# A change to a kernel

A Trainium2 kernel in Tile. Each change is traced through the code before it is run; then its result is given, and at the end why.

## The inputs

From the reference program:

~~~python
D_MODEL = 1024
BATCH = 1
SEQ = 256
DEPTH = 1
CHUNK = 64
GMLP_BLOCK = 128
GMLP_GROUPS = 4
GMLP_WIDTH = D_MODEL
GMLP_GROUP_DIM = GMLP_WIDTH // GMLP_GROUPS
SB_HEADS = 16
SB_HEAD_DIM = 64
SB_WIDTH = SB_HEADS * SB_HEAD_DIM
SB_QBLOCK = 128
D_FF = 2816
N_BRANCHES = 2
D_IN = 2 * GMLP_WIDTH + 3 * SB_WIDTH + N_BRANCHES * D_MODEL
EPS = 1e-6
DEPTH_2 = 2
N_HEADS = 16
HEAD_DIM = D_MODEL // N_HEADS
D_FF_2 = 4 * D_MODEL
N_A_LAYERS = DEPTH_2 // 2
N_B_LAYERS = DEPTH_2 - N_A_LAYERS
MOBA_BLOCK = 256
MOBA_TOPK = 3
MOBA_Q_CHUNK = 16
FOX_Q_BLOCK = 128
RMS_EPS = 1e-6
NEG_INF = -1e30
_drawn_inputs = setup_inputs
def setup_inputs(seed=0):
    out = dict(first_inputs(seed))
    for name, value in second_inputs(seed + 1).items():
        if name != "x":
            out[name + "_2"] = value
    return out
def setup_inputs(seed=0):
    import zlib
    import numpy as np
    out = dict(_drawn_inputs(seed))
    spreads = {}
    factors = {'b_gate': 5.164,
     'gmlp_ln_g': 4.17,
     'gmlp_ln_b': 3.738,
     'ff2_norm': 2.975,
     'attn_norm_2': 8.0,
     'kv_norm_2': 8.0,
     'mlp_norm_2': 3.553,
     'final_norm_2': 2.854}
    for name, (base, spread) in spreads.items():
        noise = np.random.default_rng([zlib.crc32(name.encode()), seed]).standard_normal(out[name].shape)
        drawn = base * np.exp(spread * noise) if base else spread * noise
        out[name] = __import__('jax').numpy.asarray(drawn.astype(out[name].dtype))
    for name, factor in factors.items():
        out[name] = (out[name] * factor).astype(out[name].dtype)
    return out
~~~

## The kernel

This version passes the check below. Parts that the changes do not touch are left out, as marked.

~~~python
from contextlib import ExitStack
import concourse.bass as bass
import concourse.tile as tile
from concourse import mybir
from concourse._compat import with_exitstack
F32 = mybir.dt.float32
F32R = mybir.dt.float32r
BF = mybir.dt.bfloat16
I32 = mybir.dt.int32
AF = mybir.ActivationFunctionType
OP = mybir.AluOpType
AX = mybir.AxisListType
D = 1024
T = 256
DFF = 2816
DFF2 = 4096
EPS = 1e-6
NEG = -1e30
RAW = 6
HI = 5
LO = 4
class Group:
    def __init__(self, ring, srcs, ktiles, xin, tok=False, stagger=0, wide=False):
        self.ring, self.srcs, self.ktiles, self.xin = ring, srcs, ktiles, xin
        self.tok, self.stagger, self.wide = tok, stagger, wide
        self.width = sum(c for _, _, c in srcs)
        self.banks = self.width // (128 if wide else 256)
        self.kph = 1024 // self.width
        self.ps = None
# ... lines 30 to 38 left out
):
    nc = tc.nc
    V, S, PE = nc.vector, nc.scalar, nc.tensor
    consts = ctx.enter_context(tc.tile_pool(name="consts", bufs=1))
    raws = ctx.enter_context(tc.tile_pool(name="raws", bufs=RAW))
    whis = ctx.enter_context(tc.tile_pool(name="whis", bufs=HI))
    wlos = ctx.enter_context(tc.tile_pool(name="wlos", bufs=LO))
    big = ctx.enter_context(tc.tile_pool(name="big", bufs=1))
    tmps = ctx.enter_context(tc.tile_pool(name="tmps", bufs=9))
    smalls = ctx.enter_context(tc.tile_pool(name="smalls", bufs=4))
    psum = ctx.enter_context(tc.tile_pool(name="psum", bufs=4, space=bass.MemoryType.PSUM))
    dram = ctx.enter_context(tc.tile_pool(name="dram", bufs=1, space=bass.MemoryType.DRAM))
    ctx.enter_context(tc.manual_schedule())
    def slot(i, shape, dt=F32, name="slot"):
        return big.tile(shape, dt, name=f"{name}{i}", tag=f"s{i}")
    def temp(dt=F32, name="tmp"):
        return tmps.tile([128, 768], dt, name=name, tag="tmp")
    def bank(ring):
        return psum.tile([128, 512], F32, name=f"ps{ring}", tag=f"ps{ring}")
    def flip(ring):
        return {"A": "B", "B": "A"}[ring]
    def both(ap):
        return ap.rearrange("p a t -> p (a t)")
    def raw32(ap):
        return ap.bitcast(F32)
    def v2(ap):
        return ap.rearrange("p (a b) -> p a b", a=2)
    def bc2(ap):
        return ap[:, None, :].to_broadcast([128, 2, T])
    halves, units, events, before, between = [], [], {}, {}, {}
    def at(u, fn, *a):
        events.setdefault(int(u), []).append((fn, a))
    def pre(u, fn, *a):
        before.setdefault(int(u), []).append((fn, a))
    def mid(u, fn, *a):
        between.setdefault(int(u), []).append((fn, a))
    def add(g):
        g.u0 = len(units)
        hs = []
        for k0 in range(0, g.ktiles, g.kph):
            hs.append(len(halves))
            halves.append((g, k0))
        n = len(hs) - g.stagger
        units.extend((g, [h]) for h in hs[:n])
        if g.stagger:
            units.append((g, hs[n:]))
        g.u1 = len(units) - 1
        return g
    raw_t, hi_t, lo_t = {}, {}, {}
    state = {"hi": 0, "lo": 0, "dma": 0}
    def issue_dma():
# ... lines 90 to 94 left out
        t = raws.tile([128, g.kph, g.width], F32, name="raw", tag="raw")
        raw_t[h] = t
        off = 0
        for i, (ap, c0, cols) in enumerate(g.srcs):
# ... lines 99 to 104 left out
    def split_hi(n):
        while state["hi"] <= min(n, len(halves) - 1):
            h = state["hi"]
            state["hi"] += 1
            hi_t[h] = whis.tile([128, 1024], F32R, name="whi", tag="whi")
            S.activation(hi_t[h], raw_t[h].rearrange("p k c -> p (k c)"), AF.Copy)
    def split_lo(n):
        while state["lo"] <= min(n, len(halves) - 1):
            h = state["lo"]
            state["lo"] += 1
            lo_t[h] = wlos.tile([128, 1024], F32R, name="wlo", tag="wlo")
            V.tensor_sub(lo_t[h], raw_t.pop(h).rearrange("p k c -> p (k c)"), raw32(hi_t[h]))
            issue_dma()
    def unit_mm(u):
# ... lines 119 to 123 left out
        def mm(b, dst, lhsT, rhs, stop):
            PE.matmul(dst, lhsT, rhs, start=not g.started[b], stop=stop, skip_group_check=True)
            g.started[b] = True
        def orders(i):
            return (("hi", "lo") if i % 2 == 0 or u < 4 else ("lo", "hi")) if g.wide else ((0, 1, 2),)
        def ws(h, kl, b, parts=(0, 1, 2), end=True):
            k = halves[h][1] + kl
            last = end and k == g.ktiles - 1
            if g.wide:
# ... lines 133 to 139 left out
                for i in parts if len(parts) == 1 else ():
                    mm(b, g.ps[b][:, T:] if i == 1 else g.ps[b][:, :T], wl if i == 2 else wh,
                       x[:, int(i == 1), :], False)
                return
            for j in range(2):
# ... lines 145 to 151 left out
        def tsm(h, kl, tok, chs, c=slice(0, 512), d=0):
# ... lines 153 to 156 left out
            for w in (hi_t[h], lo_t[h]):
                for ch in chs:
                    col = kl * g.width + ch * 512
                    b = tok * nch + ch + d
                    mm(b, g.ps[b][:, :c.stop - c.start], xh, w[:, col + c.start:col + c.stop], False)
            for ch in chs:
                col = kl * g.width + ch * 512
                b = tok * nch + ch + d
                mm(b, g.ps[b][:, :c.stop - c.start], xl, hi_t[h][:, col + c.start:col + c.stop], last)
        if g.tok:
            nch = g.width // 512
            if len(hs) > 1:
                for b in range(g.banks):
                    n = 1 if b < g.banks - 1 else 2
                    for i in range(n):
                        if i:
                            g.ps.append(bank(flip(g.ring)))
                            g.started.append(False)
                        for h, kl in seq:
                            tsm(h, kl, b // nch, (b % nch,), slice(i * 512 // n, (i + 1) * 512 // n), i)
# ... lines 177 to 180 left out
        elif len(hs) > 1:
            for b in range(g.banks):
                o = orders(u - g.u0 + b)
                for i in o:
                    for h, kl in seq:
# ... lines 186 to 193 left out
        else:
            o = orders(u - g.u0)
            for i in o:
                if u == 1 and i == o[-1]:
# ... lines 198 to 201 left out
    gains0 = tmps.tile([128, 768], F32, name="gains0", tag="tmp")
    V.memset(gains0[:, :128], 0.0)
    jp = consts.tile([128, 128], I32)
    nc.gpsimd.iota(jp, pattern=[[1, 128]], base=0, channel_multiplier=-1)
    ident = consts.tile([128, 128], F32)
    V.tensor_scalar(ident, jp, 0.0, None, op0=OP.is_equal)
    x_in = slot(0, [128, 2, D], name="xin")
    gains = consts.tile([128, 128], F32)
    V.memset(gains, 0.0)
    def rows(ap, r, n, dst=gains, eng=nc.sync):
        eng.dma_start(dst[r:r + n, :128], bass.AP(tensor=ap.tensor, offset=ap.offset, ap=[[128, n], [1, 128]]))
    def load_x(eng, b):
        eng.dma_start(
            x_in[:, :, b * 256:(b + 1) * 256],
            bass.AP(tensor=x.tensor, offset=x.offset + b * 256, ap=[[D, 128], [128 * D, 2], [1, 256]]))
# ... lines 217 to 219 left out
    bs_bc = consts.tile([128, 4, 128], F32)
    w_s = consts.tile([128, 4, 128], F32)
    wf_raw = consts.tile([128, 8, 16], F32)
    bf_col = consts.tile([16, 1], F32)
    def load_consts():
        rows(mix_norm, G_MIX, 8)
        rows(ff2_norm, G_FF2, 8)
        rows(final_norm, G_FIN, 8)
        rows(attn_norm_2, G_AT, 16)
        rows(kv_norm_2, G_KV, 8)
        rows(mlp_norm_2, G_MLP, 16)
        rows(b_gate, G_BG, 16)
        for dst, ap, pat in (
                (w_s, gmlp_w_s, [[128, 128], [128 * 128, 4], [1, 128]]),
                (bs_bc, gmlp_b_s, [[0, 128], [128, 4], [1, 128]]),
                (wf_raw, w_f_2, [[16, 128], [128 * 16, 8], [1, 16]]),
                (bf_col, b_f_2, [[1, 16], [1, 1]])):
            nc.sync.dma_start(dst, bass.AP(tensor=ap.tensor, offset=ap.offset, ap=pat))
    gcol = consts.tile([128, 128], F32)
    gfa = consts.tile([128, 8], F32)
    ones = consts.tile([128, 128], F32)
    V.memset(ones, 1.0)
    eps = consts.tile([128, 1], F32)
    V.memset(eps, EPS)
    one = ones[:, 0:1]
    eps2 = consts.tile([128, 1], F32)
    V.memset(eps2, EPS * EPS)
    xT = consts.tile([128, 8, T], F32)
    identb = consts.tile([128, 128], BF)
    maskS = consts.tile([128, 2, 128], BF)
    maskF = consts.tile([128, 256], BF)
    tri = consts.tile([128, 128], F32R)
    nones = consts.tile([128, 128], F32R)
    dist = consts.tile([128, 384], F32)
    maskA = consts.tile([128, 384], F32)
    wmT = consts.tile([128, 4, 128], F32)
    def late_consts(i):
        if i == 0:
            V.tensor_copy(identb, ident)
            for j in range(2):
                V.tensor_scalar(maskS[:, j, :], jp, 0.0, NEG, op0=OP.is_le, op1=OP.mult)
                V.tensor_scalar(maskF[:, j * 128:(j + 1) * 128], jp, 0.0, NEG, op0=OP.is_gt, op1=OP.mult)
        elif i == 1:
            V.tensor_scalar(tri, jp, 0.0, -1.0, op0=OP.is_le, op1=OP.mult)
            V.tensor_scalar(nones, ones, -1.0, None, op0=OP.mult)
            V.tensor_scalar(dist[:, 256:384], jp, -1.0, None, op0=OP.mult)
            V.tensor_copy(dist[:, 128:256], dist[:, 256:384])
        else:
            V.tensor_scalar(dist[:, 0:128], dist[:, 256:384], 128.0, None, op0=OP.add)
            V.memset(maskA[:, 0:128], 0.0)
            V.tensor_scalar(maskA[:, 128:256], jp, 0.0, NEG, op0=OP.is_gt, op1=OP.mult)
            V.tensor_scalar(maskA[:, 256:384], jp, 0.0, NEG, op0=OP.is_gt, op1=OP.mult)
    def w_s_prep(ring):
        p = bank(ring)
        for g in range(4):
            PE.transpose(p[:, g * 128:(g + 1) * 128], w_s[:, g, :], ident)
        V.tensor_copy(wmT, p.rearrange("p (g t) -> p g t", g=4))
        V.memset(wmT[64:128, :, 0:64], 0.0)
    def hn_tile():
        return [big.tile([128, 8, 2, T], F32R, name="hn", tag="hn")]
    def part(ts, k, i, n=1):
        per = 8 // len(ts) if len(ts) == 1 else 4
        v = ts[k // per][:, k % per:k % per + n, i, :]
        return v if n > 1 else v[:, 0, :]
    def xpair(ts, k):
        per = 8 // len(ts) if len(ts) == 1 else 4
        return ts[k // per][:, k % per]
    def split(hi, lo, src):
        S.activation(hi, src, AF.Copy)
        V.tensor_sub(lo, src, raw32(hi))
    def second(g, p, name="gs"):
        t = v2(temp(name=name)[:, :512])
        for j in range(2):
            S.activation(t[:, j, :], g.ps[2 * p + j][:, T:], AF.Copy)
        return t
    def first(g, p, t):
        for j in range(2):
            V.tensor_add(t[:, j, :], g.ps[2 * p + j][:, :T], t[:, j, :])
    def splits(n0, outs, i):
        for k in (n0, n0 + 1):
            for ts, cols in outs:
                if i == 0:
                    S.activation(part(ts, k, 0), xT[:, k, :], AF.Copy, scale=cols[:, k:k + 1])
                else:
                    V.scalar_tensor_tensor(part(ts, k, 1), xT[:, k, :], cols[:, k:k + 1], raw32(part(ts, k, 0)),
                                           op0=OP.mult, op1=OP.subtract)
    def resid(g, b, alpha, outs):
        xb = xT[:, 2 * b:2 * b + 2, :]
        V.scalar_tensor_tensor(xb, v2(g.ps[b]), alpha, xb, op0=OP.mult, op1=OP.add)
        splits(2 * b, outs, 0)
        splits(2 * b, outs, 1)
    def resid_wide(u, g, p, n0, alpha, outs):
        t = second(g, p, "rs")
        xb = xT[:, n0:n0 + 2, :]
        def add_on():
            V.scalar_tensor_tensor(xb, t, alpha, xb, op0=OP.mult, op1=OP.add)
            for j in range(2):
                V.scalar_tensor_tensor(xb[:, j, :], g.ps[2 * p + j][:, :T], alpha, xb[:, j, :],
                                       op0=OP.mult, op1=OP.add)
        pre(u + 1, add_on)
        mid(u + 1, splits, n0, outs, 0)
        pre(u + 2, splits, n0, outs, 1)
    R = {}
    def squares(half, cols=None):
        sq = []
        for b in (2 * half, 2 * half + 1):
            t = temp(name="sq")
            if cols is None:
                S.activation(v2(t[:, :512]), xT[:, 2 * b:2 * b + 2, :], AF.Square)
            else:
                for j in range(2):
                    k = 2 * b + j
                    S.activation(t[:, j * T:(j + 1) * T], xT[:, k, :], AF.Square, scale=cols[:, k:k + 1])
            sq.append(t[:, :512])
        return sq
    def norm_at(u, ring, two=False, cols=False, fring=None):
        n = 512 if two else T
        gains_of = (None, gcol[:, G_FIN:G_FIN + 8]) if two else (None,)
        def a0():
            R.clear()
            R["acc"] = smalls.tile([128, 2, T], F32, name="acc", tag="acc", bufs=1)
            R["half"] = [squares(0, c) for c in gains_of]
        def a1():
            R["sq"] = [squares(1, c) for c in gains_of]
            for sq in R["half"]:
                V.tensor_add(sq[0], sq[0], sq[1])
        def b(i):
            h, sq = R["half"][i][0], R["sq"][i]
            V.tensor_add(sq[0], sq[0], sq[1])
            V.tensor_add(h, h, sq[0])
            V.tensor_add(R["acc"][:, i, :], h[:, :T], h[:, T:])
        def c():
            p = bank(ring)
            R["p"] = p
            PE.matmul(p[:, :n], ones, both(R["acc"])[:, :n], start=True, stop=True)
            r = smalls.tile([128, T], F32, name="rstd", tag="rstd", bufs=2)
            S.activation(r, p[:, :T], AF.Sqrt, bias=eps, scale=1.0 / D)
            R["r"] = r
        def d():
            r = R["r"]
            V.reciprocal(r, r)
            if not two:
                e(r)
        def d2():
            r = smalls.tile([128, T], F32, name="rstd2", tag="rstd", bufs=2)
            S.activation(r, R["p"][:, :T], AF.Copy, scale=EPS)
            V.tensor_add(r, r, R["p"][:, T:2 * T])
            S.activation(r, r, AF.Sqrt, bias=eps2, scale=1.0 / D)
            V.reciprocal(r, r)
            e(r)
        def d3(ks):
            for k in ks:
                V.scalar_tensor_tensor(xT[:, k, :], xT[:, k, :], gcol[:, G_FIN + k:G_FIN + k + 1], R["r"],
                                       op0=OP.mult, op1=OP.mult)
        def e(r):
            R["bc"] = r
            if cols:
                rq = smalls.tile([128, T], F32, name="rq", tag="rq", bufs=1)
                V.tensor_scalar(rq, r, 0.125, None, op0=OP.mult)
                R["q"] = rq
        def f():
            r = R["bc"]
            p = bank(fring or ring)
            for t in range(2):
                PE.transpose(p[:, t * 128:(t + 1) * 128], r[:, t * 128:(t + 1) * 128], ident)
            rc = smalls.tile([128, 2], F32, name="rcol", tag="rcol", bufs=2)
            V.tensor_copy(rc, p[:, :T].rearrange("p (t c) -> p t c", t=2)[:, :, 0])
            R["col"] = rc
        late = u == 0
        u += 2 * late
        pre(u + 1, a0)
        pre(u + 2, a1)
        mid(u + 2, b, 0)
        if two:
            mid(u + 3, b, 1)
        v = u + 4 if two else u + 3
        at(v, c)
        if two:
            pre(v + 1, d2)
            pre(v + 4, d)
            for i in range(4):
                pre(v + 5 + i, d3, (2 * i, 2 * i + 1))
        else:
            pre(v + 1, d)
        if cols:
            at(v + 3, f)
    def colsof(base, i=0):
        return gcol[:, base + 8 * i:base + 8 * i + 8]
    A, B = "A", "B"
    cur = {}
    def hn_in(k, nt):
        return xpair(cur["hn"], k)
    def fixed_in(name):
        def f(k, nt):
            ts = cur[name]
            assert (id(ts), k) in ready, (name, k)
            return xpair(ts, k)
        return f
    ready = set()
    def hidden(name, slots):
        def mk():
            cur[name] = [slot(i, [128, 4, 2, T], F32R, name=name) for i in slots]
        return mk
    def put_hidden(u, name, nt, src):
        ts = cur[name]
        def lo():
            V.tensor_sub(part(ts, nt, 1, 2), src, raw32(part(ts, nt, 0, 2)))
            ready.update((id(ts), nt + j) for j in range(2))
        S.activation(part(ts, nt, 0, 2), src, AF.Copy)
        pre(u + 1, lo)
    def ffn(ring, name, wg, wu, wd, slots):
        r, lead = ring, None
        for i in range(DFF // 256):
            g = add(Group(r, [(wg, 256 * i, 256), (wu, 256 * i, 256)], 8, hn_in, wide=True))
            if lead is None:
                lead = g
                at(g.u0, hidden(name, slots))
                norm_at(g.u0, flip(r) if g.u0 else r)
            def gate2(g=g):
                g.gate = second(g, 0, "gt")
            def early(g=g):
                first(g, 0, g.gate)
                first(g, 1, g.up)
            def gate1(g=g):
                if g.u0:
                    first(g, 0, g.gate)
                V.tensor_mul(g.gate, g.gate, bc2(R["bc"]))
            def gate0(g=g):
                S.activation(g.gate, g.gate, AF.Silu)
                if g.u0:
                    g.up = second(g, 1, "ut")
            def up2(g=g):
                g.up = second(g, 1, "ut")
            def up1(g=g):
                if g.u0:
                    first(g, 1, g.up)
                V.tensor_mul(g.up, g.up, bc2(R["bc"]))
                V.tensor_mul(g.up, g.up, g.gate)
            def up0(g=g, i=i):
                put_hidden(g.ev + 2, name, 2 * i, g.up)
            g.ev = max(g.u1, lead.u0 + 4 + (lead.u0 == 0))
            if g.u0 == 0:
                at(4, gate2)
                at(4, up2)
                pre(5, early)
            else:
                at(g.ev, gate2)
            pre(g.ev + 1, gate1)
            mid(g.ev + 1, gate0)
            pre(g.ev + 2, up1)
            mid(g.ev + 2, up0)
            r = flip(r)
        return down(r, wd, DFF // 128, fixed_in(name))
    def down(r, w, ktiles, xin, stagger=2):
        return [add(Group((r, flip(r))[i], [(w, 512 * i, 512)], ktiles, xin, stagger=i * stagger, wide=True))
                for i in range(2)]
    at(10, w_s_prep, B)
    for i in range(3):
        at(13 + 2 * i, late_consts, i)
    g1, u1, d1 = ff1_w_gate[0], ff1_w_up[0], ff1_w_down[0]
    ff1 = ffn(A, "ffa", g1, u1, d1, (1, 2, 3, 4, 5, 6))
    def resid_to(gs, alpha, bases, second=(8, 2)):
        outs = []
        def mk():
            cur["hn"] = hn_tile()
            outs.append((cur["hn"], bases[0]()))
        def mk2():
            if len(bases) > 1:
                cur["hn2"] = [slot(i, [128, 4, 2, T], F32R, name="kv") for i in second]
                outs.append((cur["hn2"], bases[1]()))
        at(gs[0].u1, mk)
        at(gs[0].u1, mk2)
        for i in range(4):
            if len(gs) > 1:
                g, p = gs[i // 2], i % 2
                u = g.u1 + p * (1 if g.stagger else 2)
                at(u, lambda u=u, g=g, p=p, i=i: resid_wide(u, g, p, 2 * i, alpha, outs))
            else:
                at(gs[0].u1 + i // 2, lambda i=i: resid(gs[0], i, alpha, outs))
    resid_to(ff1, 0.5, [lambda: colsof(G_MIX)])
    win = w_in[0]
    r = flip(ff1[1].ring)
    gates = []
    for i in range(4):
        gates.append(add(Group(r, [(win, 5120 + i * 512, 512)], 8, hn_in, wide=True)))
        r = flip(r)
    norm_at(gates[0].u0, flip(gates[0].ring), cols=True, fring=gates[0].ring)
    lnp = {}
    def ln_load():
        lnp["t"] = slot(2, [128, 2, D], name="lnp")
        for i, ap in enumerate((gmlp_ln_g, gmlp_ln_b)):
            S.dma_start(lnp["t"][:, i, :], bass.AP(tensor=ap.tensor, offset=ap.offset, ap=[[0, 128], [1, D]]))
    at(gates[0].u0 + 3, ln_load)
    def gate_evac(u, g, q, p):
        i, nt = q // 2, 4 * (q % 2) + 2 * p
        if nt == 0:
            cur["gate", i] = slot((0, 7)[i], [128, 8, T], name="gate")
        t = second(g, p, "gl")
        def g1():
            first(g, p, t)
            V.tensor_mul(t, t, bc2(R["bc"]))
        def g0():
            for j in range(2):
                S.activation(cur["gate", i][:, nt + j, :], t[:, j, :], AF.Sigmoid,
                             bias=gcol[:, G_BG + 8 * i + nt + j:G_BG + 8 * i + nt + j + 1])
        pre(u + 1, g1)
        mid(u + 1, g0)
    for q, g in enumerate(gates):
        for p in range(2):
            u = max(g.u1, gates[0].u0 + 4) + p
            at(u, gate_evac, u, g, q, p)
    gv = add(Group(r, [(win, D, D)], 8, hn_in, tok=True))
    gu = []
    for i in range(2):
        r = flip(r)
        gu.append(add(Group(r, [(win, 512 * i, 512)], 8, hn_in, wide=True)))
    def gv_evac(b):
        if b == 0:
            cur["gv"] = slot(8, [128, 2, D], name="gv")
        t, ch = divmod(b, 2)
        S.activation(cur["gv"][:, t, ch * 512:(ch + 1) * 512], gv.ps[b], AF.Gelu, scale=R["col"][:, t:t + 1])
    def gu_evac(u, b):
        if b == 0:
            cur["u"] = slot(1, [128, 8, T], name="u")
        t = second(gu[b // 2], b % 2, "ul")
        def g1():
            first(gu[b // 2], b % 2, t)
            V.tensor_mul(t, t, bc2(R["bc"]))
        pre(u + 1, g1)
        mid(u + 1, S.activation, cur["u"][:, 2 * b:2 * b + 2, :], t, AF.Gelu)
    def ln_stats():
        mv = smalls.tile([128, 8, 2], F32, name="mv", tag="mv", bufs=1)
        for i in range(8):
            t, g = divmod(i, 4)
            st = smalls.tile([128, 6], F32, name="st", tag="st", bufs=4)
            V.bn_stats(st, cur["gv"][:, t, g * 256:(g + 1) * 256])
            V.bn_aggr(mv[:, i, :], st)
        rs = smalls.tile([128, 8], F32, name="lnr", tag="lnr", bufs=1)
        S.activation(rs, mv[:, :, 1], AF.Sqrt, bias=eps, scale=1.0)
        V.reciprocal(rs, rs)
        lnp["mv"], lnp["rs"] = mv, rs
    def ln_apply(hf, t):
        for g in (2 * hf, 2 * hf + 1):
            i = 4 * t + g
            xg = cur["gv"][:, t, g * 256:(g + 1) * 256]
            V.tensor_scalar(xg, xg, lnp["mv"][:, i, 0:1], lnp["rs"][:, i:i + 1],
                            op0=OP.subtract, op1=OP.mult)
        c = slice(hf * 512, (hf + 1) * 512)
        xt = cur["gv"][:, t, c]
        V.tensor_mul(xt, xt, lnp["t"][:, 0, c])
        V.tensor_add(xt, xt, lnp["t"][:, 1, c])
    SP = r
    def spatial_pe(b):
        p = cur["sp", b] = bank(SP)
        for j in range(2):
            ct = 2 * b + j
            for n in range(2):
                PE.matmul(p[:, (2 * j + n) * 128:(2 * j + n + 1) * 128],
                          cur["gv"][:, n, ct * 128:(ct + 1) * 128], wmT[:, b, :], start=True, stop=True)
    def spatial_evac(u, b):
        if b == 0:
            cur["ya"] = [slot(i, [128, 4, 2, T], F32R, name="ya") for i in (3, 4)]
        t = temp(name="sm")
        V.tensor_add(t[:, :512].rearrange("p (a b) -> p a b", a=4),
                     cur["sp", b].rearrange("p (a b) -> p a b", a=4),
                     bs_bc[:, b, None, :].to_broadcast([128, 4, 128]))
        V.tensor_mul(v2(t[:, :512]), v2(t[:, :512]), cur["u"][:, 2 * b:2 * b + 2, :])
        yh, yl = (part(cur["ya"], 2 * b, i, 2) for i in range(2))
        S.activation(yh, v2(t[:, :512]), AF.Copy)
        mid(u, V.tensor_sub, yl, v2(t[:, :512]), raw32(yh))
    for b in range(4):
        at(gv.u1 + (b + 1) // 2, gv_evac, b)
        at(gu[b // 2].u1 + b % 2, gu_evac, gu[b // 2].u1 + b % 2, b)
    pre(gv.u1 + 4, ln_stats)
    for i in range(4):
        pre(gv.u1 + 5 + i, ln_apply, i // 2, i % 2)
    for b in range(4):
        at(gu[1].u1 + 2 + b, spatial_pe, b)
        pre(gu[1].u1 + 4 + b, spatial_evac, gu[1].u1 + 4 + b, b)
    def qk_evac(u, g, gi, slots):
        qk = slot(slots[gi % 2], [128, 4, 2, T], F32R, name="qk")
        ts = []
        cur.pop(("qk", gi), None)
        for i in range(2):
            t = v2(temp(name="qkt")[:, :512])
            V.tensor_mul(t, v2(g.ps[i]), bc2(R["q"] if i == 0 else R["bc"]))
            S.activation(qk[:, 2 * i], t, AF.Copy)
            ts.append(t)
        def b():
            for i in range(2):
                V.tensor_sub(qk[:, 2 * i + 1], ts[i], raw32(qk[:, 2 * i]))
            cur["qk", gi] = qk
        pre(u + 1, b)
    def v_evac(g, ch, s):
        if ch == 0:
            cur["v"] = slot(s, [128, 2, D], name="v")
        for t in range(2):
            S.activation(cur["v"][:, t, ch * 512:(ch + 1) * 512], g.ps[t], AF.Copy, scale=R["col"][:, t:t + 1])
    def qkv_groups(ring, wq, q0, wk, k0, wv, v0, kin, slots, vslot, wait=0):
        def xin(k, nt):
            return hn_in(k, nt) if nt < 2 else kin(k, nt)
        qs = []
        def qk(gi):
            g = add(Group(ring, [(wq, q0 + 256 * gi, 256), (wk, k0 + 256 * gi, 256)], 8, xin))
            g.ev = max(g.u1, qs[0].u0 + wait + gi if qs else g.u0 + wait)
            at(g.ev, qk_evac, g.ev, g, gi, slots)
            qs.append(g)
        def vg(ch):
            g = add(Group(ring, [(wv, v0 + 512 * ch, 512)], 8, kin, tok=True))
            at(g.u1, v_evac, g, ch, vslot)
            vs.append(g)
# ... lines 631 to 637 left out
        return qs, vs
    def pair_units(qs, vs, step, lag, first=1):
        us = []
        for p in range(8):
            u = max(qs[p // 2].ev + 1, vs[p // 4].u1 + 1 - lag, qs[0].u0 + first)
            if us:
                u = max(u, us[-1] + step)
            us.append(u)
        return us
    def qk_of(p):
        qk = cur["qk", p // 2]
        return [qk[:, i, p % 2, :] for i in range(4)]
    def pv(p, w, hb):
        vv = cur["v"]
        for t, k, c0 in ((0, 0, 0), (1, 0, 128), (1, 1, 256)):
            for h in range(2):
                c = (2 * p + h) * 64
                PE.matmul(hb[t][64 * h:64 * h + 64, 384:512], vv[:, k, c:c + 64],
                          w[:, h * 384 + c0:h * 384 + c0 + 128], start=k == 0, stop=k == t, skip_group_check=True)
    def pv_out(u, p, hb, name):
        ts = cur[name]
        yh, yl = (part(ts, p, i) for i in range(2))
        for t in range(2):
            S.activation(yh[:, t * 128:(t + 1) * 128], hb[t][:, 384:512], AF.Copy)
        def lo():
            for t in range(2):
                V.tensor_sub(yl[:, t * 128:(t + 1) * 128], hb[t][:, 384:512], raw32(yh[:, t * 128:(t + 1) * 128]))
            ready.add((id(ts), p))
        pre(u + 1, lo)
    def scores(banks, c, n, left, right, cl, cr, start):
        for i, j in ((0, 0), (0, 1), (1, 0)):
            for h in range(2):
                rw = slice(64 * h, 64 * h + 64)
                PE.matmul(banks[h][:, c:c + n], left[i][rw, cl:cl + 128], right[j][rw, cr:cr + n],
                          start=start and i + j == 0, stop=i == 1, skip_group_check=True)
    sb = {}
    def stick_1(ring, p):
        qh, ql, kh, kl = qk_of(p)
        hb = [bank(ring), bank(ring)]
        sb[p] = hb
        scores(hb, 0, 256, (kh, kl), (qh, ql), 0, 0, True)
        scores(hb, 256, 128, (kh, kl), (qh, ql), 128, 128, False)
        a = temp(name="za")
        for h in range(2):
            PE.matmul(v2(hb[h])[:, :, 0:128], identb, maskS, start=False, stop=True, skip_group_check=True)
            V.tensor_scalar(a[:, h * 384:h * 384 + 384], hb[h][:, :384], 30.0, None, op0=OP.min)
        sb[p, "a"] = a
    def stick_2(p):
        a = sb[p, "a"]
        S.activation(a, a, AF.Exp)
        S.activation(a, a, AF.Ln, bias=one)
    def stick_2b(p):
        hb = sb[p]
        a = sb[p, "a"]
        for h in range(2):
            ah = a[:, h * 384:h * 384 + 384]
            V.tensor_max(ah, hb[h][:, :384], ah)
        h, l = temp(F32R, name="sph"), temp(F32R, name="spl")
        S.activation(h, a, AF.Copy)
        sb[p, "s"] = (h, l)
    def stick_2c(p):
        h, l = sb[p, "s"]
        V.tensor_sub(l, sb[p, "a"], raw32(h))
# ... lines 701 to 717 left out
    def last_pv(u, name):
        pv(7, sb[7, "w"], sb[7])
        pv_out(u, 7, sb[7], name)
    QR = flip(SP)
# ... lines 722 to 735 left out
    def brA_evac(g, i, b):
        n0 = 4 * i + 2 * b
        ga = cur["gate", 0][:, n0:n0 + 2, :]
        V.tensor_mul(ga, ga, v2(g.ps[b]))
# ... lines 740 to 742 left out
    def brB_evac(banks):
# ... lines 744 to 747 left out
        def lo(i):
            b = banks[i]
            V.tensor_sub(part(mg, 2 * b, 1, 2), ts[i], raw32(part(mg, 2 * b, 0, 2)))
            ready.update((id(mg), 2 * b + j) for j in range(2))
        for i, b in enumerate(banks):
            tv = v2(temp(name="mt")[:, :512])
            V.tensor_mul(tv, cur["gate", 1][:, 2 * b:2 * b + 2, :], v2(brB.ps[b]))
            if i:
                lo(i - 1)
            V.tensor_add(tv, tv, cur["gate", 0][:, 2 * b:2 * b + 2, :])
            S.activation(part(mg, 2 * b, 0, 2), tv, AF.Copy)
            ts.append(tv)
        lo(1)
    at(brB.u1, brB_evac, (0, 1))
    at(brB.u1 + 1, brB_evac, (2, 3))
    wout = down(SP, w_out[0], 8, fixed_in("mg"))
    resid_to(wout, 1.0, [lambda: colsof(G_FF2)])
    ff2 = ffn(flip(wout[1].ring), "ffb", ff2_w_gate[0], ff2_w_up[0], ff2_w_down[0], (5, 6, 7, 8, 0, 1))
    resid_to(ff2, 0.5, [lambda: gfa])
    def soft_1(ring, p, terms, ct=None):
        qh, ql, kh, kl = qk_of(p)
        hb = [bank(ring), bank(ring)]
        sb[p] = hb
        scores(hb, 0, 256, (qh, ql), (kh, kl), 128, 0, True)
        scores(hb, 256, 128, (qh, ql), (kh, kl), 0, 0, False)
        s = temp(name="sc")
        mx = smalls.tile([128, 2, 2], F32, name="mx", tag="mx", bufs=3)
        for h in range(2):
            if ct is not None:
                PE.matmul(hb[h][:, 128:384], identb, maskF, start=False, stop=True, skip_group_check=True)
            ts = terms(2 * p + h)
            for j, (a, b) in enumerate(((0, 256), (256, 384))):
                V.tensor_tensor_reduce(s[:, h * 384 + a:h * 384 + b], hb[h][:, a:b], ts[j], scale=1.0,
                                       scalar=-3e38, op0=OP.add, op1=OP.max, accum_out=mx[:, h, j:j + 1])
        if ct is None:
            V.tensor_scalar(mx, mx, -1.0, None, op0=OP.mult)
        else:
            c = cur["ct"][:, :, 2 * p:2 * p + 2].rearrange("p j h -> p h j")
# ... lines 786 to 788 left out
    def soft_2(p):
        s, mx = sb[p, "s"]
        sm = smalls.tile([128, 4], F32, name="sm", tag="smx", bufs=3)
        V.memset(sm, 0.0)
        cols = ((0, 256), (256, 384), (384, 640), (640, 768))
        for i, (a, b) in enumerate(cols):
            S.activation(s[:, a:b], s[:, a:b], AF.Exp, bias=mx[:, i:i + 1], accum_out=sm[:, i:i + 1])
        sb[p, "m"] = sm
    def soft_2b(p):
        s, sm = sb[p, "s"][0], sb[p, "m"]
        V.reciprocal(sm, sm)
        for i, (a, b) in enumerate(((0, 256), (256, 384), (384, 640), (640, 768))):
            V.tensor_scalar(s[:, a:b], s[:, a:b], sm[:, i:i + 1], None, op0=OP.mult)
    def soft_3(u, p, name):
        hb = sb[p]
        s = sb[p, "s"][0]
        w = temp(name="pw")
        for h in range(2):
            o = h * 384
            PE.transpose(hb[h][:, 0:128], s[:, o + 256:o + 384], ident)
            PE.transpose(hb[h][:, 128:256], s[:, o:o + 128], ident)
            PE.transpose(hb[h][:, 256:384], s[:, o + 128:o + 256], ident)
        if p:
            pv(p - 1, sb[p - 1, "w"], hb)
        for h in range(2):
            S.activation(w[:, h * 384:h * 384 + 384], hb[h][:, :384], AF.Copy)
        if p:
            pv_out(u, p - 1, hb, name)
        sb[p, "w"] = w
    slopes = [2.0 ** (-8.0 * (i + 1) / 16) for i in range(16)]
    def moba_bias(h):
        if h % 5 == 0 and h < 15:
            cur["bias", h // 5] = slot(2 + h // 5, [128, 5, 384], name="bias")
        if h < 15:
            bt = cur["bias", h // 5][:, h % 5, :]
        else:
            bt = cur["bias", 3] = consts.tile([128, 384], F32, name="bias15")
        V.scalar_tensor_tensor(bt, dist, -slopes[h], maskA, op0=OP.mult, op1=OP.add)
    def moba_terms(h):
        bt = cur["bias", h // 5][:, h % 5, :] if h < 15 else cur["bias", 3]
        return bt[:, :256], bt[:, 256:]
    def fox_terms(h):
        ncb = cur["ncb"][h // 8][:, h % 8, :]
        return ncb, ncb[:, :128]
    def soft_attention(qs, vs, ring, name, terms, first, ct=None):
        for p, u in enumerate(pair_units(qs, vs, 2, 2, first)):
            at(u, soft_1, ring, p, terms, ct)
            at(u, soft_2, p)
            (at if any(g.ev == u + 1 for g in qs) else mid)(u + 1, soft_2b, p)
            at(u + 2, soft_3, u + 2, p, name)
        at(u + 3, last_pv, u + 3, name)
    def mlp(ring, name, w, slots):
        r, lead = ring, None
        for i in range(8):
            g = add(Group(r, [(w, 512 * i, 512)], 8, hn_in, wide=True))
            if i == 0:
                at(g.u0, hidden(name, slots))
                norm_at(g.u0, flip(r))
            def evac(u, g, i, p):
                t = second(g, p, "rl")
                def e1():
                    first(g, p, t)
                    V.scalar_tensor_tensor(t, t, 0.0, bc2(R["bc"]), op0=OP.max, op1=OP.mult)
                def e0():
                    S.activation(t, t, AF.Square)
                    put_hidden(u + 1, name, 4 * i + 2 * p, t)
                pre(u + 1, e1)
                mid(u + 1, e0)
            lead = g if i == 0 else lead
            for p in range(2):
                u = max(g.u1, lead.u0 + 4) + p
                at(u, evac, u, g, i, p)
            r = flip(r)
        return r
    for h in range(16):
        at(ff2[0].u0 + 2 + h, moba_bias, h)
    wqkv = moba_w_qkv_2[0]
    r = flip(ff2[1].ring)
    qs, vs = qkv_groups(r, wqkv, 0, wqkv, D, wqkv, 2 * D, hn_in, (1, 7), 0, wait=7)
    norm_at(qs[0].u0, flip(r), two=True, cols=True)
    at(qs[0].u1, hidden("oa", (8, 5)))
    wo = add(Group(r, [(w_o_2[0], 0, D)], 8, fixed_in("oa"), stagger=2))
    soft_attention(qs, vs, flip(r), "oa", moba_terms, 8)
    resid_to([wo], 1.0, [lambda: colsof(G_MLP)])
    r = mlp(flip(r), "ma", w_up_2[0], (2, 3, 4, 0, 1, 6, 7, 5))
    dn = down(r, w_down_2[0], 32, fixed_in("ma"))
    resid_to(dn, 1.0, [lambda: colsof(G_AT, 1), lambda: colsof(G_KV)])
    def kv_in(k, nt):
        return xpair(cur["hn2"], k)
    FR = flip(dn[1].ring)
    FP = flip(FR)
    qs, vs = qkv_groups(FR, fox_w_q_2[0], 0, w_kv_2, 0, w_kv_2, D, kv_in, (0, 1), 6, wait=5)
    norm_at(qs[0].u0, FP, cols=True)
    fx = {}
    def fox_f0():
        fx["wf"] = wf = slot(7, [128, 2, 8, 128], F32R, name="wf")
        nc.gpsimd.memset(raw32(wf), 0.0)
        split(wf[:, 0, :, 0:16], wf[:, 1, :, 0:16], wf_raw)
    def fox_f1():
        wf = fx["wf"]
        p = bank(FP)
        for k in range(8):
            h, l = (kv_in(k, 0)[:, i, :] for i in range(2))
            PE.matmul(p[:, :T], wf[:, 0, k, :], h, start=k == 0, stop=False, skip_group_check=True)
            PE.matmul(p[:, :T], wf[:, 0, k, :], l, start=False, stop=False, skip_group_check=True)
            PE.matmul(p[:, :T], wf[:, 1, k, :], h, start=False, stop=k == 7, skip_group_check=True)
        fx["p"] = p
    def fox_f2():
        fv, av = temp(name="f")[:16, :T], temp(name="fa")[:16, :T]
        V.tensor_mul(fv, fx["p"][:16, :T], R["bc"][:16, :])
        V.tensor_scalar(fv, fv, bf_col[:, 0:1], None, op0=OP.add)
        V.tensor_scalar(av, fv, -30.0, None, op0=OP.max)
        S.activation(av, av, AF.Exp, scale=-1.0)
        S.activation(av, av, AF.Ln, bias=one[:16])
        fx["f"] = fv, av
        fx["cpad"] = cpad = temp(name="cpad")
        nc.gpsimd.memset(cpad[:, :512], 0.0)
    def fox_f3():
        fv, av = fx["f"]
        cpad = fx["cpad"]
        V.scalar_tensor_tensor(fv, av, -1.0, fv, op0=OP.mult, op1=OP.min)
        V.tensor_tensor_scan(cpad[:16, :T], one[:16].to_broadcast([16, T]), fv, 0.0, OP.mult, OP.add)
        V.tensor_scalar(cpad[:16, T:512], cpad[:16, :T], -1.0, None, op0=OP.mult)
    def fox_out():
        fx["d"] = dram.tile([16, T], F32, name="ncd")
        S.dma_start(fx["d"], fx["cpad"][:16, T:512])
        cur["ncb"] = [slot(4, [128, 8, T], name="ncb"), slot(5, [128, 8, T], name="ncb")]
    def fox_f3b():
        cpad = fx["cpad"]
        p = bank(FP)
        for t in range(2):
            PE.transpose(p[:, t * 128:(t + 1) * 128], cpad[:, t * 128:(t + 1) * 128], ident)
        ct = smalls.tile([128, 2, 16], F32, name="ct", tag="ct", bufs=1)
        for t in range(2):
            V.tensor_copy(ct[:, 1 - t, :], p[:, t * 128:t * 128 + 16])
        cur["ct"] = ct
    def fox_f4(j):
        d = fx["d"][4 * j:4 * j + 4, :]
        S.dma_start(cur["ncb"][j // 2][:, 4 * j % 8:4 * j % 8 + 4, :],
                    bass.AP(tensor=d.tensor, offset=d.offset, ap=[[0, 128], [T, 4], [1, T]]))
    u = qs[0].u0
    at(u, fox_f0)
    at(u + 2, fox_f1)
    pre(u + 5, S.preload_act_table_set, "natural_log_exp_and_others")
    pre(u + 5, fox_f2)
    pre(u + 6, fox_f3)
    at(u + 6, fox_out)
    for j in range(4):
# ... lines 937 to 939 left out
    wo = add(Group(FR, [(w_o_2[1], 0, D)], 8, fixed_in("ob"), stagger=2))
    soft_attention(qs, vs, FP, "ob", fox_terms, 12, True)
    resid_to([wo], 1.0, [lambda: colsof(G_MLP, 1)])
    r = mlp(FP, "mb", w_up_2[1], (8, 0, 1, 4, 5, 6, 7, 3))
    last = add(Group(r, [(w_down_2[1], 0, D)], 32, fixed_in("mb"), tok=True, stagger=4))
    fin = {}
    def x_back():
        fin["x"] = slot(2, [128, 2, D], name="xtok")
        gs = big.tile([128, 2, D], F32, name="fings", tag="hn")
        fin["g"], fin["sq"] = gs[:, 0, :], gs[:, 1, :]
        S.dma_start(fin["g"], bass.AP(tensor=final_norm_2.tensor, offset=final_norm_2.offset,
                                      ap=[[0, 128], [1, D]]))
        for b in range(4):
            t, hf = divmod(b, 2)
            p = bank(flip(last.ring))
            for k in range(4):
                PE.transpose(p[:, k * 128:(k + 1) * 128], xT[:, hf * 4 + k, t * 128:(t + 1) * 128], ident)
            V.tensor_copy(fin["x"][:, t, hf * 512:(hf + 1) * 512], p)
    at(last.u0 + 6, x_back)
    def finish():
        sss, rs, ys = [], [], {}
        for t in range(2):
            sss.append(smalls.tile([128, 3], F32, name="ss", tag="ss", bufs=2))
            rs.append(smalls.tile([128, 1], F32, name="fr", tag="fr", bufs=2))
            V.memset(sss[t], 0.0)
        def add(t, hf, part=None):
            n = 512 if part is None else 256
            c = hf * 512 + (part or 0) * n
            xh = fin["x"][:, t, c:c + (n if part else 512)]
            V.tensor_add(xh, xh, last.ps[4][:, :n] if part else last.ps[2 * t + hf])
            xh = fin["x"][:, t, c:c + n]
            S.activation(fin["sq"][:, c:c + n], xh, AF.Square, accum_out=sss[t][:, hf + (part or 0):hf + (part or 0) + 1])
        def gain(t, hf, c=0, n=512):
            if c == 0:
                ys[t, hf] = temp(name="yo")[:, :512]
            o = hf * 512 + c
            V.tensor_mul(ys[t, hf][:, c:c + n], fin["x"][:, t, o:o + n], fin["g"][:, o:o + n])
        def norm(t):
            if t:
                S.activation(rs[t], sss[t][:, 2:3], AF.Sqrt, bias=rs[t], scale=1.0 / D)
            else:
                V.reduce_sum(rs[t], sss[t], axis=AX.X)
                S.activation(rs[t], rs[t], AF.Sqrt, bias=eps, scale=1.0 / D)
        def store(t):
            V.reciprocal(rs[t], rs[t])
            V.tensor_scalar(ys[t, 0], ys[t, 0], rs[t], None, op0=OP.mult)
            c = 320 if t else 0
            if t:
                S.activation(ys[t, 1][:, :c], ys[t, 1][:, :c], AF.Copy, scale=rs[t])
            V.tensor_scalar(ys[t, 1][:, c:], ys[t, 1][:, c:], rs[t], None, op0=OP.mult)
            for hf in range(2):
                (S if t and hf else nc.sync).dma_start(
                    bass.AP(tensor=out.tensor, offset=out.offset + t * 128 * D + hf * 512,
                            ap=[[D, 128], [1, 512]]), ys[t, hf])
# ... lines 994 to 1020 left out
    for _ in range(RAW - 3):
# ... lines 1022 to 1024 left out
    def warm_up(n):
        for _ in range(n):
            PE.transpose(warm[:, :128], ident, ident)
    cur["hn"] = hn_tile()
    xps = {}
    def first_half():
        g = halves[0][0]
        state["hi"] = state["lo"] = 1
        wh, wl = whis.tile([128, 1024], F32R, name="whi", tag="whi"), wlos.tile([128, 1024], F32R, name="wlo", tag="wlo")
        hi_t[0], lo_t[0] = wh, wl
        wh, wl = (t.rearrange("p (k c) -> p k c", c=g.width) for t in (wh, wl))
        w = raw_t.pop(0)
        parts = [slice(i * 128, i * 128 + 128) for i in range(g.banks)]
        return ([lambda c=c: S.activation(wh[:, :, c], w[:, :, c], AF.Copy) for c in parts],
                [lambda c=c: V.tensor_sub(wl[:, :, c], w[:, :, c], raw32(wh[:, :, c])) for c in parts])
    def x_turn(b):
        xps[b] = bank(B)
        for t in range(2):
            for j in range(2):
                k = 2 * b + j
                PE.transpose(xps[b][:, j * T + t * 128:j * T + (t + 1) * 128],
                             x_in[:, t, k * 128:(k + 1) * 128], ident)
# ... lines 1047 to 1069 left out
    def x_keep():
        for b in range(4):
            if b % 2:
                V.tensor_copy(xT[:, 2 * b:2 * b + 2, :], v2(xps[b]))
            else:
                S.activation(xT[:, 2 * b:2 * b + 2, :], v2(xps[b]), AF.Copy)
    def second_chunk():
        split_lo(1)
        x_bank(2)
    def third_chunk():
        split_hi(2)
        split_lo(2)
        x_bank(3)
        split_hi(3)
        split_lo(3)
    for i, fn in ((2, x_keep), (1, third_chunk), (0, second_chunk)):
        events.setdefault(i, []).insert(0, (fn, ()))
    def all_gains():
        p = bank(A)
        PE.transpose(p[:, :128], gains, ident)
        V.tensor_copy(gcol[:, 8:128], p[:, 8:128])
        V.tensor_mul(gfa, gcol[:, G_FIN:G_FIN + 8], gcol[:, G_AT:G_AT + 8])
# ... lines 1092 to 1106 left out
_INS = [
# ... lines 1108 to 1112 left out
_OUTS = [((1, 256, 1024), "float32")]
def kernel(**inputs):
# ... lines 1115 to 1121 left out
    for name in _INS:
        a = _np.ascontiguousarray(inputs[name])
        arrays[f"in_{name}_dram"] = a
        args.append(nc.dram_tensor(f"in_{name}_dram", a.shape, _mybir.dt.from_np(a.dtype), kind="ExternalInput").ap())
    for i, (shape, dtype) in enumerate(_OUTS):
        dt = _mybir.dt.from_np(_np.dtype(dtype))
        args.append(nc.dram_tensor(f"out_{i}_dram", shape, dt, kind="ExternalOutput").ap())
# ... lines 1129 to 1134 left out
~~~

## The check

Each version is built for the chip and then run in the instruction-level simulator with its race detector on. The run must end, and the outputs must be finite and agree with the reference within bounds. A version can fail by a data race, a semaphore race, a deadlock, NaN or inf, wrong values, a read of memory that it has not written, or a refusal by the build. The simulator fills memory that was never written with NaN and refuses most reads of bytes that still belong to an earlier tile. Tile gives a tile its slot at its first write; tiles of one tag take their slots in the order in which the code first writes them, while other ready work may be reordered; a deadlock over slots is found when the kernel is built.

## Change 1, to the kernel above

~~~diff
--- before.py
+++ after.py
@@ -239,6 +239,8 @@
     gfa = consts.tile([128, 8], F32)
     ones = consts.tile([128, 128], F32)
     V.memset(ones, 1.0)
+    nones = consts.tile([128, 128], F32R)
+    V.tensor_scalar(nones, ones, -1.0, None, op0=OP.mult)
     eps = consts.tile([128, 1], F32)
     V.memset(eps, EPS)
     one = ones[:, 0:1]
@@ -249,7 +251,6 @@
     maskS = consts.tile([128, 2, 128], BF)
     maskF = consts.tile([128, 256], BF)
     tri = consts.tile([128, 128], F32R)
-    nones = consts.tile([128, 128], F32R)
     dist = consts.tile([128, 384], F32)
     maskA = consts.tile([128, 384], F32)
     wmT = consts.tile([128, 4, 128], F32)
@@ -261,7 +262,6 @@
                 V.tensor_scalar(maskF[:, j * 128:(j + 1) * 128], jp, 0.0, NEG, op0=OP.is_gt, op1=OP.mult)
         elif i == 1:
             V.tensor_scalar(tri, jp, 0.0, -1.0, op0=OP.is_le, op1=OP.mult)
-            V.tensor_scalar(nones, ones, -1.0, None, op0=OP.mult)
             V.tensor_scalar(dist[:, 256:384], jp, -1.0, None, op0=OP.mult)
             V.tensor_copy(dist[:, 128:256], dist[:, 256:384])
         else:
@@ -332,12 +332,12 @@
                     S.activation(t[:, j * T:(j + 1) * T], xT[:, k, :], AF.Square, scale=cols[:, k:k + 1])
             sq.append(t[:, :512])
         return sq
-    def norm_at(u, ring, two=False, cols=False, fring=None):
+    def norm_at(u, ring, two=False, cols=False, own=False):
         n = 512 if two else T
         gains_of = (None, gcol[:, G_FIN:G_FIN + 8]) if two else (None,)
         def a0():
             R.clear()
-            R["acc"] = smalls.tile([128, 2, T], F32, name="acc", tag="acc", bufs=1)
+            R["acc"] = []
             R["half"] = [squares(0, c) for c in gains_of]
         def a1():
             R["sq"] = [squares(1, c) for c in gains_of]
@@ -347,13 +347,22 @@
             h, sq = R["half"][i][0], R["sq"][i]
             V.tensor_add(sq[0], sq[0], sq[1])
             V.tensor_add(h, h, sq[0])
-            V.tensor_add(R["acc"][:, i, :], h[:, :T], h[:, T:])
+            V.tensor_add(h[:, :T], h[:, :T], h[:, T:])
+            a = temp(F32R, name="acc")
+            S.activation(a[:, :T], h[:, :T], AF.Copy)
+            R["acc"].append((a, h))
+        def b2(i):
+            a, h = R["acc"][i]
+            V.tensor_sub(a[:, T:2 * T], h[:, :T], raw32(a[:, :T]))
         def c():
             p = bank(ring)
             R["p"] = p
-            PE.matmul(p[:, :n], ones, both(R["acc"])[:, :n], start=True, stop=True)
+            for i, (a, _) in enumerate(R["acc"]):
+                for j in range(2):
+                    PE.matmul(p[:, i * T:(i + 1) * T], nones, a[:, j * T:(j + 1) * T], start=i + j == 0, stop=j == 1,
+                              skip_group_check=True)
             r = smalls.tile([128, T], F32, name="rstd", tag="rstd", bufs=2)
-            S.activation(r, p[:, :T], AF.Sqrt, bias=eps, scale=1.0 / D)
+            S.activation(r, p[:, :T], AF.Sqrt, bias=eps, scale=-1.0 / D)
             R["r"] = r
         def d():
             r = R["r"]
@@ -364,7 +373,7 @@
             r = smalls.tile([128, T], F32, name="rstd2", tag="rstd", bufs=2)
             S.activation(r, R["p"][:, :T], AF.Copy, scale=EPS)
             V.tensor_add(r, r, R["p"][:, T:2 * T])
-            S.activation(r, r, AF.Sqrt, bias=eps2, scale=1.0 / D)
+            S.activation(r, r, AF.Sqrt, bias=eps2, scale=-1.0 / D)
             V.reciprocal(r, r)
             e(r)
         def d3(ks):
@@ -379,20 +388,25 @@
                 R["q"] = rq
         def f():
             r = R["bc"]
-            p = bank(fring or ring)
+            p = bank(ring)
             for t in range(2):
                 PE.transpose(p[:, t * 128:(t + 1) * 128], r[:, t * 128:(t + 1) * 128], ident)
             rc = smalls.tile([128, 2], F32, name="rcol", tag="rcol", bufs=2)
             V.tensor_copy(rc, p[:, :T].rearrange("p (t c) -> p t c", t=2)[:, :, 0])
             R["col"] = rc
-        late = u == 0
-        u += 2 * late
-        pre(u + 1, a0)
-        pre(u + 2, a1)
-        mid(u + 2, b, 0)
+        u0 = u
+        if u == 0:
+            u += 1
+            pre(u + 2, a0)
+        else:
+            pre(u + 1, a0)
+        pre(u + 2 + (u == 1), a1)
+        mid(u + 2 + (u == 1), b, 0)
+        pre(u + 3 + (u == 1), b2, 0)
         if two:
             mid(u + 3, b, 1)
-        v = u + 4 if two else u + 3
+            mid(u + 4, b2, 1)
+        v = u0 + 4 + own
         at(v, c)
         if two:
             pre(v + 1, d2)
@@ -434,34 +448,34 @@
             if lead is None:
                 lead = g
                 at(g.u0, hidden(name, slots))
-                norm_at(g.u0, flip(r) if g.u0 else r)
+                norm_at(g.u0, r, own=True)
             def gate2(g=g):
                 g.gate = second(g, 0, "gt")
             def early(g=g):
                 first(g, 0, g.gate)
                 first(g, 1, g.up)
             def gate1(g=g):
-                if g.u0:
+                if g is not lead:
                     first(g, 0, g.gate)
                 V.tensor_mul(g.gate, g.gate, bc2(R["bc"]))
             def gate0(g=g):
                 S.activation(g.gate, g.gate, AF.Silu)
-                if g.u0:
+                if g is not lead:
                     g.up = second(g, 1, "ut")
             def up2(g=g):
                 g.up = second(g, 1, "ut")
             def up1(g=g):
-                if g.u0:
+                if g is not lead:
                     first(g, 1, g.up)
                 V.tensor_mul(g.up, g.up, bc2(R["bc"]))
                 V.tensor_mul(g.up, g.up, g.gate)
             def up0(g=g, i=i):
                 put_hidden(g.ev + 2, name, 2 * i, g.up)
-            g.ev = max(g.u1, lead.u0 + 4 + (lead.u0 == 0))
-            if g.u0 == 0:
-                at(4, gate2)
-                at(4, up2)
-                pre(5, early)
+            g.ev = max(g.u1, lead.u0 + 5)
+            if g is lead:
+                at(g.u0 + 4 - (g.u0 > 0), gate2)
+                at(g.u0 + 4, up2)
+                pre(g.u0 + 5, early)
             else:
                 at(g.ev, gate2)
             pre(g.ev + 1, gate1)
@@ -503,7 +517,7 @@
     for i in range(4):
         gates.append(add(Group(r, [(win, 5120 + i * 512, 512)], 8, hn_in, wide=True)))
         r = flip(r)
-    norm_at(gates[0].u0, flip(gates[0].ring), cols=True, fring=gates[0].ring)
+    norm_at(gates[0].u0, gates[0].ring, cols=True, own=True)
     lnp = {}
     def ln_load():
         lnp["t"] = slot(2, [128, 2, D], name="lnp")
@@ -515,15 +529,18 @@
         if nt == 0:
             cur["gate", i] = slot((0, 7)[i], [128, 8, T], name="gate")
         t = second(g, p, "gl")
+        late = g is gates[0]
         def g1():
             first(g, p, t)
+        def g2():
             V.tensor_mul(t, t, bc2(R["bc"]))
         def g0():
             for j in range(2):
                 S.activation(cur["gate", i][:, nt + j, :], t[:, j, :], AF.Sigmoid,
                              bias=gcol[:, G_BG + 8 * i + nt + j:G_BG + 8 * i + nt + j + 1])
         pre(u + 1, g1)
-        mid(u + 1, g0)
+        pre(u + 1 + late, g2)
+        mid(u + 1 + late, g0)
     for q, g in enumerate(gates):
         for p in range(2):
             u = max(g.u1, gates[0].u0 + 4) + p
@@ -843,17 +860,18 @@
             g = add(Group(r, [(w, 512 * i, 512)], 8, hn_in, wide=True))
             if i == 0:
                 at(g.u0, hidden(name, slots))
-                norm_at(g.u0, flip(r))
+                norm_at(g.u0, r, own=True)
             def evac(u, g, i, p):
                 t = second(g, p, "rl")
+                late = g is lead
                 def e1():
-                    first(g, p, t)
                     V.scalar_tensor_tensor(t, t, 0.0, bc2(R["bc"]), op0=OP.max, op1=OP.mult)
                 def e0():
                     S.activation(t, t, AF.Square)
-                    put_hidden(u + 1, name, 4 * i + 2 * p, t)
-                pre(u + 1, e1)
-                mid(u + 1, e0)
+                    put_hidden(u + 1 + late, name, 4 * i + 2 * p, t)
+                pre(u + 1, first, g, p, t)
+                pre(u + 1 + late, e1)
+                mid(u + 1 + late, e0)
             lead = g if i == 0 else lead
             for p in range(2):
                 u = max(g.u1, lead.u0 + 4) + p
~~~

### Trace

1. The hunks in order.
- `nones` (consts, F32R, 128x128) is written right after `ones`; its write in `late_consts(1)` goes.
- `norm_at`: `fring` becomes `own`. The `acc` smalls tile becomes a "tmp" tile holding hi/lo halves, with new `b2`; `c` uses `nones`, and the scales turn negative.
- `f` takes `bank(ring)`; the offsets of `a0`, `a1`, `b`, `b2` and `v` are rewritten.
- `ffn`: the norm bank is on the group's own ring; the lead group is evacuated early; `g.ev` is at least `lead.u0 + 5`.
- gates: `norm_at(gates[0].u0, gates[0].ring, cols=True, own=True)`; `gate_evac` gets `g2`, one unit later for group 0.
- `mlp`: own ring, with e1/e0 one unit later for the lead.
The unchanged `if cols: at(v + 3, f)` still closes `norm_at`.

2. `nones`. Does anything read it before it is written? `V.memset(ones, 1.0)` stands just before the new `V.tensor_scalar(nones, ones, ...)`, both ahead of every unit, and the write goes to an F32R tile as the removed line did. The earliest new reader is `c` at unit 5. Closed.

3. Signs. The matmul with `nones` gives -sum in every row. `AF.Sqrt, bias=eps, scale=-1.0 / D` restores sum/D + eps. In `d2`, EPS*(-S1) + (-S2) is negated by the same scale, then eps2 is added. Right.

4. Flags in `c`. For `two`, the matmuls are (i,j) = (0,0) start, (0,1), (1,0), (1,1), with the second group at columns 256..511 of the same bank. Is (1,0) without start a stale accumulation? The Trainium skill's PSUM page says that `first_mm` clears the bits of the whole 2 KiB bank in the written quadrants, so (1,0) meets clear bits and overwrites, and (1,1) adds. Closed by `start=i + j == 0`.

5. Split halves. `a[:, :T]` gets the rounded `h`, `a[:, T:2T]` the remainder, 512 of 768 columns. The `c` loop over `j in range(2)` reads exactly those. Writers: for u0=0, `b` at mid(4), `b2` at pre(5), `c` at(5). For an own norm with u0>0: mid(u0+2), pre(u0+3), at(u0+5). For `two`: `b(1)` at mid(u0+3), `b2(1)` at mid(u0+4), `c` at(u0+4). The last needs mid to run before at within a unit, which the left-out driver decides; nothing printed contradicts it.

6. Bank budget. The psum pool has `bufs=4` per tag, so ring A has 4 banks and ring B has 4. A wide group of width 512 has `self.banks = 512 // 128 = 4`, a whole ring, and `kph = 1024 // 512 = 2`. With 8 ktiles it has 4 halves, hence 4 units. Each unit carries two k-tiles for all four column blocks, so all four accumulators stay open over those 4 units. The body of `unit_mm` is partly left out.

7. First `ffn`, lead u0=0, ring A. `gate2` and `up2` are at(4), `early` at pre(5), so all four banks of group 0 have been read by pre(5). `c` at(5) takes one A bank, released by its Sqrt. Group 2 reuses A from unit 8. Between 5 and 8 there is room. For `ffb` the same holds with `gate2` at(u0+3), `up2` at(u0+4), `early` pre(u0+5), `c` at(u0+5). `d` at pre(u0+6) is registered ahead of `gate1` at pre(u0+6), so `R["bc"]` exists. Closed.

8. `mlp`. Lead evacs are at u0+4 and u0+5. By pre(u0+5) `first` has read the last of ps[0] and ps[1], so `c` at(u0+5) has a free bank. e1 for p=0 is at pre(u0+6), after `d`, which was registered at build time. e0 at mid(u0+6) calls `put_hidden(u + 2, ...)`, whose `lo` is pre(u0+7), still in the future. `late = g is lead` is evaluated when evac runs, when `lead` is group 0. Closed.

9. gates, `c` and `g2`. With u = gates[0].u0, `v = u0 + 4 + own` = u+5. Group 0 (ring r, units u..u+3) is evacuated at u+4 and u+5, with `first` at pre(u+5) and pre(u+6). `c` at(u+5) finds ps[0] and ps[1] released. `g2` for p=0 is at pre(u+6), after `d`. Closed.

10. gates, `f`. It now runs at v+3 = u+8, and its bank is `bank(ring)` with ring = gates[0].ring. Which tiles of that ring live then? The loop flips r each turn: gates[0] on r at u..u+3, gates[1] on the other ring at u+4..u+7, gates[2] on r at u+8..u+11, gates[3] at u+12..u+15. Before the change `f` came at u+3+3 = u+6, after group 0's evacuation at pre(u+6) and before gates[2] started. That window is now missed by one unit past its end.

11. Does at(u+8) come after the matmuls of unit u+8? Handlers such as `at(gv.u1 + (b + 1) // 2, gv_evac, b)`, at gv.u1 for b=0, and `at(g.ev, gate2)` with `g.ev = g.u1` read a group's finished banks, so at(u) follows the matmuls of unit u. By at(u+8), then, gates[2] has first-written its four banks, and the ring has no slot left. The new `f` tile is the fifth in tag ps{r}, and its first write is `PE.transpose(p[:, t * 128:...], r[...], ident)`.

12. Can one of the four be released without the transposes? The releases are the reads in `gate_evac` for gates[2]: `u = max(g.u1, ...) + p` = u+11 and u+12, `second` then `first`. Those read sums needing the matmuls of units u+9, u+10 and u+11 on PE. Those matmuls stand after `f` in the code, and the kernel is under `tc.manual_schedule()`, so they sit behind the transposes in PE's program order; the skill's TensorE page lets only LDWEIGHTS be pulled ahead, while MATMULs stay in order. Thus the transpose waits for a slot, the slot for the evacuation, the evacuation for matmuls behind the transpose. A cycle. Norm bank `R["p"]` is no escape: it was already released and is among the four taken by gates[2].

13. Other users of `f`. moba: own is False, `v` = u0+4 as before, ring flip(r), where the QKV groups do not sit. fox: `v` moves from u0+3 to u0+4, `f` from u0+6 to u0+7, ring FP, with no projection groups on it. `R["col"]` for `v_evac` then comes at u0+7, the moba timing; the order in `qkv_groups` is partly left out. `fox_f2` at pre(u0+5) is registered after `d`. No fault shown.

14. Temps. The lead adds early `gate`/`up` and an acc tile to four squares: 7 of 9 "tmp" slots, with the squares dying at `b`, so no shortage is visible there.

15. Weighing. The arithmetic, flags and first-norm timing hold. The gates norm places `f` at unit u0+8 on a ring filled by gates[2], a four-slot cycle that no schedule respecting PE's order escapes. It is met while slots are given out at build, before any value is computed. The residual doubt is in the left-out driver and `unit_mm`. The forecast is a deadlock over PSUM slots.

Verdict before the run: it deadlocks (chance of passing: 4 in 100).

### Result

The version deadlocked.

~~~text
DeadlockException: Deadlock detected!
Tile psB_2308 (needed by I-2309, InstMatmult from kernel.py::393) is waiting for a slot of tag 'psB' (without tag= or offset=, a tile's tag is its name) of pool 'psum' (bufs=4); all of that tag's slots are held by psB_2288, psB_2289, psB_2290, psB_2291.
Tile raw_2323 (needed by I-2324, InstDMACopy from kernel.py::100) is waiting for a slot of tag 'raw' (without tag= or offset=, a tile's tag is its name) of pool 'raws' (bufs=6); all of that tag's slots are held by raw_2136, raw_2161, raw_2193, raw_2229, raw_2254, raw_2284.
If the tiles on a line above must be live at the same time, raise bufs= for their tag or give some of them another tag.
  line 1147, in kernel: with _tile.TileContext(nc) as tc:
~~~

## Trying a fix

Steps 10 to 12 found it: I-2309, a transpose in `f`, needs a fifth `psB` tile while psB_2288 to psB_2291 belong to gates[2]. A repair can place `f` after `d` but before gates[2] opens, for own-ring norms only; `v + 3 - own` gives u+7.

~~~diff
--- before.py
+++ after.py
@@ -417,5 +417,5 @@
             pre(v + 1, d)
         if cols:
-            at(v + 3, f)
+            at(v + 3 - own, f)
     def colsof(base, i=0):
         return gcol[:, base + 8 * i:base + 8 * i + 8]
~~~

At u+7 group 0's banks were last read at pre(u+6) and the norm bank earlier, so the transposes get a slot; their reader `V.tensor_copy` needs no later matmul. `d` at pre(u+6) has set `R["bc"]`. The moba and fox norms keep their unit, since `own` is False there. The residual risk is a later fault that the first hid, in temps or in the fox timing, where left-out lines decide. Chance of passing: 86 in 100.

The patched version passed the check.

The run confirms that `f` at u+7 finds a free slot and that the whole version passes in the simulator; the patched version was not run on a chip. It does not prove each hunk alone. The patch cures the fault for the check. The change had delayed `f` by two units, from u+6 to u+8, and the patch takes one of them back. By the printed code u+6, after `d` at pre(u+6), is another place, but it was not run.

## Why change 1 failed

The rule is that a ring has four slots per tag, by `bufs=4`, and that PE's matmuls and transposes stay in program order, by `tc.manual_schedule()`. Under `tc.manual_schedule()` a helper whose first write is on PE must therefore get a slot whose release needs no matmul that stands behind the helper in the code. Once a wide group has taken all four slots and still has matmuls to come, there is none. Here a safe gap for `f` runs from `d` at pre(u+6) to the first matmul of gates[2] in unit u+8.

Before the change, `v` was u0+3, so `at(v + 3, f)` put `f` at u+6, inside that gap. The change moved `v` by two units and left the offset alone.

On a chip. The build stops while the instructions are being ordered, so no program exists and nothing reaches a chip.

The trace in hindsight. Steps 10 to 12 decided it, and they hold. Recounted, step 14 is false in one point: not all squares die at `b`, because `b` keeps `h`, the first square tile, in `R["acc"]` and `b2` still reads it. Its count of 7 of 9 slots does not change, and the verdict does not rest on it. The four named holders and the waiting matmul support step 11's inference that at(u) runs after the matmuls of unit u, which rested in part on the left-out driver. Step 5's assumption that mid precedes at, and step 13's remark on `qkv_groups`, rested on left-out lines. The patched version keeps both arrangements, and its pass supports them in the simulator.

To carry over. When a norm or other helper is delayed and moved onto a ring that wide groups also use, recompute the unit of every bank it takes, including offsets derived from an unchanged line such as `at(v + 3, f)`. For each, check that one slot of the ring is free or is released without any matmul or evacuation read that comes later in the code. `c` at u+5 meets this after only the first two banks of group 0 are evacuated; `f` at u+8 does not, because gates[2] has opened all four banks and has matmuls left.
